# A change to a kernel

A Trainium2 kernel in raw Bass. Each change is traced through the code before it is run; then its result is given, and at the end why.

## The inputs

From the reference program:

~~~python
D_MODEL = 1024
BATCH = 1
SEQ = 512
DEPTH = 1
DEC_BATCH = 8
DEC_SEQ = 16
PAST_LEN = 256
CHUNK = 64
N_META = 16
META_CHUNK = -1
Q_BLOCK = 128
D_CONV = D_MODEL
CONV_W = 3
N_HEADS = 8
D_QK = 64
D_V = 2 * D_QK
D_ATTN = N_HEADS * D_V
PROJ_SIZES = (D_CONV, D_CONV, D_CONV, N_HEADS * 2 * D_QK, N_HEADS * 2 * D_QK, D_ATTN, D_MODEL, D_MODEL)
PROJ_SPLITS = (D_CONV, 2 * D_CONV, 3 * D_CONV, 3 * D_CONV + N_HEADS * 2 * D_QK, 3 * D_CONV + N_HEADS * 4 * D_QK, 3 * D_CONV + N_HEADS * 4 * D_QK + D_ATTN, 3 * D_CONV + N_HEADS * 4 * D_QK + D_ATTN + D_MODEL)
D_PROJ = 3 * D_CONV + N_HEADS * 4 * D_QK + D_ATTN + 2 * D_MODEL
N_GROUPS = 4
EXP_PER_GROUP = 8
N_EXPERTS = N_GROUPS * EXP_PER_GROUP
TOP_K_INNER = 2
D_EXPERT = D_MODEL // 4
ALPHA = (2.0 * DEPTH) ** 0.25
BETA = (8.0 * DEPTH) ** -0.25
LN_EPS = 1e-5
RMS_EPS = 1e-5
kernel_name = 'hybrid_conv_diffattn_hmoe_stream_step'
_drawn_inputs = setup_inputs
def setup_inputs(seed: int = 0) -> dict:
    key = jax.random.key(seed)
    ks = jax.random.split(key, 24)
    nrm = jax.random.normal
    f32 = jnp.float32
    return {
        'x_prompt': nrm(ks[0], (BATCH, SEQ, D_MODEL), f32),
        'x_sample': nrm(ks[1], (DEC_BATCH, DEC_SEQ, D_MODEL), f32),
        'cache_k': nrm(ks[2], (DEPTH, DEC_BATCH, N_META + PAST_LEN, N_HEADS, 2 * D_QK), f32),
        'cache_v': nrm(ks[3], (DEPTH, DEC_BATCH, N_META + PAST_LEN, N_HEADS, D_V), f32),
        'state_conv': nrm(ks[4], (DEPTH, DEC_BATCH, CONV_W - 1, D_CONV), f32),
        'meta_tokens': nrm(ks[5], (N_META, D_MODEL), f32),
        'w_in': nrm(ks[6], (DEPTH, D_MODEL, D_PROJ), f32) * D_MODEL ** -0.5,
        'conv_w': nrm(ks[7], (DEPTH, CONV_W, D_CONV), f32) * CONV_W ** -0.5,
        'lambda_qk': nrm(ks[8], (DEPTH, 4, D_QK), f32) * 0.1,
        'subln_g': 1.0 + 0.02 * nrm(ks[9], (DEPTH, D_V), f32),
        'w_branch': nrm(ks[10], (DEPTH, 2, D_CONV, D_MODEL), f32) * D_CONV ** -0.5,
        'w_out': nrm(ks[11], (DEPTH, D_MODEL, D_MODEL), f32) * (D_MODEL ** -0.5 * BETA),
        'ln1_g': 1.0 + 0.02 * nrm(ks[12], (DEPTH, D_MODEL), f32),
        'ln1_b': 0.02 * nrm(ks[13], (DEPTH, D_MODEL), f32),
        'w_group': nrm(ks[14], (DEPTH, D_MODEL, N_GROUPS), f32) * D_MODEL ** -0.5,
        'b_group': 0.01 * nrm(ks[15], (DEPTH, N_GROUPS), f32),
        'w_router': nrm(ks[16], (DEPTH, D_MODEL, N_EXPERTS), f32) * D_MODEL ** -0.5,
        'b_router': 0.01 * nrm(ks[17], (DEPTH, N_EXPERTS), f32),
        'w_gate_up': nrm(ks[18], (DEPTH, N_EXPERTS, D_MODEL, 2 * D_EXPERT), f32) * D_MODEL ** -0.5,
        'w_down': nrm(ks[19], (DEPTH, N_EXPERTS, D_EXPERT, D_MODEL), f32) * (D_EXPERT ** -0.5 * BETA),
        'ln2_g': 1.0 + 0.02 * nrm(ks[20], (DEPTH, D_MODEL), f32),
        'ln2_b': 0.02 * nrm(ks[21], (DEPTH, D_MODEL), f32),
    }
def setup_inputs(seed=0):
    import zlib
    import numpy as np
    out = dict(_drawn_inputs(seed))
    spreads = {}
    factors = {'subln_g': 6.148, 'b_group': 174.034, 'b_router': 8.0, 'ln2_g': 25.573, 'ln2_b': 23.831}
    for name, (base, spread) in spreads.items():
        noise = np.random.default_rng([zlib.crc32(name.encode()), seed]).standard_normal(out[name].shape)
        drawn = base * np.exp(spread * noise) if base else spread * noise
        out[name] = jnp.asarray(drawn.astype(out[name].dtype))
    for name, factor in factors.items():
        out[name] = (out[name] * factor).astype(out[name].dtype)
    return out
~~~

## The kernel

This version passes the check below. Parts that the changes do not touch are left out, as marked.

~~~python
from contextlib import ExitStack
import concourse.bass as bass
import numpy as np
from concourse import mybir
F32 = mybir.dt.float32
F32R = mybir.dt.float32r
U32 = mybir.dt.uint32
I32 = mybir.dt.int32
ALU = mybir.AluOpType
ACT = mybir.ActivationFunctionType
AX = mybir.AxisListType
P = 128
D = 1024
KT = D // P
META, SEQ, STREAMS, NEW, PAST = 16, 512, 8, 16, 256
SAMPLE = STREAMS * NEW
T = META + SEQ + SAMPLE
TOK = SEQ + SAMPLE
HALF = T // 2
TB = TOK // P
# ... lines 21 to 25 left out
LAM_INIT = 0.2
ALPHA = 2.0 ** 0.25
EPS = 1e-5
# ... lines 29 to 34 stand in the diff
ROUND = 1.5 * 2 ** 23
NONE = 1 << 15
COL = {"h": 0, "bg": D, "cg": 2 * D, "q": 3 * D, "k": 4 * D, "v": 5 * D, "gc": 6 * D, "ga": 7 * D}
UNITS = ["h", "cg", "bg", "gc", "ga", "k", "v", "q"]
NU = len(UNITS)
C_ID, C_SPREAD, C_MASK, C_UPPER = 0, 128, 384, 640
C_GROUP, C_EXPERT, C_BLOCK, C_FIRST, C_SIGN, C_TOKEN, C_COLUMN = 768, 800, 832, 848, 880, 881, 892
C_END = C_COLUMN + P
def constants():
# ... lines 44 to 46 left out
    for g in range(2):
        for r in range(P):
            s, q = 4 * g + r // 32, r % 16
            c[r, C_SPREAD + P * g + 16 * s + q] = 1.0
            c[r, C_MASK + P * g:C_MASK + P * (g + 1)] = np.where(row // 16 == s, 0.0, MASKED)
# ... lines 52 to 61 left out
def wait(eng, sem, value):
    if not isinstance(value, int) or value > 0:
        eng.wait_ge(sem, value)
def slab(nc, ctx, name, floats):
    base = (nc.sbuf_base + 31) // 32 * 32
    ctx.enter_context(nc.sbuf_tensor(name, [P, floats], F32))
    return lambda name, shape, dt, at: nc.alloc_sbuf_tensor_at(name, shape, dt, offset=base + 4 * at)
def project_and_attend(nc, d, keep):
    with ExitStack() as ctx:
        sb = lambda name, shape, dt=F32: ctx.enter_context(nc.sbuf_tensor(name, shape, dt))
        pb = lambda name, shape: ctx.enter_context(nc.psum_tensor(name, shape, F32))
        sem = lambda name: ctx.enter_context(nc.semaphore(name))
# ... lines 74 to 76 left out
        w_hi, w_lo = sb("w_hi", [P, 2, KT, P], F32R), sb("w_lo", [P, 2, KT, P], F32R)
# ... lines 78 to 101 left out
        x_rows = [buf[:, 8 * n:8 * n + 8, :].rearrange("p a b -> p (a b)") for buf in (k_cache, v_cache) for n in range(2)]
# ... lines 103 to 107 left out
        square, root, ones, eps, gain = sb("square", [P, TOK]), sb("root", [P, TOK]), sb("ones", [P, P]), sb("eps", [P, 1]), sb("gain", [P, 2])
# ... lines 109 to 114 left out
        ident = const[:, C_ID:C_ID + P]
# ... lines 116 to 121 left out
        s = {n: sem("a_" + n) for n in names}
        x_in = [sem(f"a_x_in{b}") for b in range(TB)]
        w_in_sem = [sem("a_w_in0"), sem("a_w_in1")]
        gate_stored = [sem("a_gate_stored0"), sem("a_gate_stored1")]
        gate_in = [sem("a_gate_in0"), sem("a_gate_in1")]
        evicted = [sem("a_evicted0"), sem("a_evicted1")]
# ... lines 128 to 217 left out
        def _(pe):
# ... lines 219 to 303 left out
            def turn_cache(i, f):
                if f % 2 == 0:
                    bank, full, free, n = bank_t, "t_full", "t_free", fill_t(i, f // 2)
                else:
                    bank, full, free, n = bank_o, "o_full", "o_free", fill_o(i, f // 2) + 1
# ... lines 309 to 437 left out
        def _(act):
# ... lines 439 to 510 left out
            def take_turned(i, b):
                act.wait_ge(s["t_full"], fill_t(i, T_PROMPT + b) + 1)
                act.copy(mixT[:, 0:b + 1, P * b:P * (b + 1)], bank_t[:, 0:P * (b + 1)].rearrange("p (t q) -> p t q", q=P))
                cols = slice(P * b, P * (b + 1))
                act.copy(mixT_meta[0:32, cols], meta_T[b]).then_inc(s["t_free"], 1)
# ... lines 516 to 519 left out
            def take_rows(i, n):
                if n == 0:
                    wait(act, s["kv_stored"], 96 * i)
                rows = (k_rows, v_rows)[n]
# ... lines 524 to 633 left out
        def _(v):
# ... lines 635 to 637 left out
                v.tensor_tensor(w_lo[:, u % 2], w_raw[:, u % 2], w_hi[:, u % 2].bitcast(F32), ALU.subtract).then_inc(s["split_lo"], 1)
# ... lines 639 to 674 left out
            def evict_cg(i):
# ... lines 676 to 687 left out
                for t in (2, 1, 0):
                    tap = taps[:, bass.ds(i, 1), t:t + 1].rearrange("p a b -> p (a b)")
                    to = conv[:, SEQ:TOK].rearrange("p (s q) -> p s q", q=NEW)
# ... lines 691 to 749 left out
            def take_turned(i, b):
                v.wait_ge(s["t_free"], fill_t(i, T_PROMPT + b) + 1)
                cols = slice(P * b, P * (b + 1))
                v.tensor_tensor(mixT_meta[32:64, cols], meta_T[b], mixT_meta[0:32, cols].bitcast(F32),
                                ALU.subtract).then_inc(s["mix_meta_lo"], 1)
                v.tensor_copy(mixT_meta[64:96, cols], mixT_meta[0:32, cols].bitcast(F32)).then_inc(s["mix_meta_copied"], 1)
# ... lines 756 to 765 left out
            def norm(i):
# ... lines 767 to 770 left out
                v.scalar_tensor_tensor(y, y, gain[:, 1:2], root[:], ALU.mult, ALU.mult).then_inc(s["normed"], 1)
            def split_conv():
                for k in range(KT):
                    v.wait_ge(s["yc_hi_done"], k + 1)
                    v.tensor_tensor(x_lo[:, k, 0:TOK], yc[:, k], x_hi[:, k, 0:TOK].bitcast(F32), ALU.subtract).then_inc(s["yc_lo_done"], 1)
            def split_head(k):
                v.wait_ge(s["ya_hi_done"], k + 1)
                v.tensor_tensor(ya_lo[:, k], ya[:, k], ya_hi[:, k].bitcast(F32), ALU.subtract).then_inc(s["ya_lo_done"], 1)
            def evict_branch(br, m, par):
                n = BRANCH[br] + m
                v.wait_ge(s["gate_ready"], KT * br + m + 1)
                for half in range(2):
                    cols = slice(TOK // 2 * half, TOK // 2 * (half + 1))
                    v.wait_ge(s["half_done"], 2 * n + half + 1)
                    to = one(yc, m, cols) if br == 0 else gated[:, cols]
                    v.tensor_tensor(to, bank_u[half][:, 0:TOK // 2], gate[:, par, cols], ALU.mult).then_inc(evicted[half], 1)
            def norm_and_evict(i):
# ... lines 788 to 797 left out
                v.scalar_tensor_tensor(y, y, gain[:, 1:2], root[:], ALU.mult, ALU.mult).then_inc(s["normed"], 1)
# ... lines 799 to 853 left out
            def second_branch(q, par, end):
# ... lines 855 to 859 left out
                if end:
                    v.wait_ge(s["gate_ready"], 2 * KT)
                    for half in range(2):
# ... lines 863 to 866 left out
                        v.tensor_tensor(one(yc, m, cols), gated[:, cols], one(yc, m, cols), ALU.add).then_inc(s["merged_done"], 1)
                        v.wait_ge(s["merged_hi"], m + half + 1)
                        v.tensor_tensor(one(x_lo, m, cols), one(yc, m, cols), one(x_hi, m, cols).bitcast(F32), ALU.subtract)
# ... lines 870 to 872 left out
                v.tensor_tensor(one(yc, m), gated, one(yc, m), ALU.add).then_inc(s["merged_done"], 1)
                v.wait_ge(s["merged_hi"], m + 1)
                v.tensor_tensor(one(x_lo, m), one(yc, m), one(x_hi, m).bitcast(F32), ALU.subtract)
            turns(v, body, second_branch)
def route(nc, d, keep):
    with ExitStack() as ctx:
        sb = lambda name, shape, dt=F32: ctx.enter_context(nc.sbuf_tensor(name, shape, dt))
        sem = lambda name: keep["sem"]("r_" + name)
        m_hi, m_lo, const, h = keep["x_hi"], keep["x_lo"], keep["const"], keep["h"]
        eid, hot, over, expd, weights, soft = keep["eid"], keep["hot"], keep["over"], keep["expd"], keep["weights"], keep["soft"]
        ident = const[:, C_ID:C_ID + P]
        up, down = keep["up_raw"][0], keep["down_raw"][0]
        w_raw = [keep["w_out_raw"][:, k, :] for k in range(2)]
        w_raw += keep["w_out_late"] + [up[:, 2 * k:2 * k + 2, :].rearrange("p a n -> p (a n)") for k in range(3)]
# ... lines 887 to 898 stand in the diff
        ones = sb("ones1", [P, P])
        above_count, spare_f = sb("above_count", [1, EXPERTS, TB - 1]), sb("spare_f", [1, 1])
        column, choice_id = keep["column"], sb("choice_id", [P, 2 * TB])
        work, rank = sb("work", [P, 2, 2, EXPERTS]), sb("rank", [P, 2, TB])
        place, of_block = sb("place", [P, TB, 2, P]), sb("of_block", [P, TB, 2, 2 * EXPERTS])
        empty = sb("empty", [P, 2 * EXPERTS])
        choice, token = keep["choice"], keep["token"]
        ps = keep["ps"]
# ... lines 907 to 922 stand in the diff
            for k in range(2, 4):
                sp.dma_start(x_rows[:, k - 2], d["x_prompt"][0, P * (k - 2):P * (k - 1), :]).then_inc(x_loaded[k - 2], 16)
# ... lines 925 to 934 stand in the diff
            sp.wait_ge(split_lo, KT)
# ... lines 936 to 942 stand in the diff
                sp.dma_start(d["h_rows"][P * b:P * (b + 1), :], h[:, b, :]).then_inc(h_stored[b % 2], 16)
            sp.wait_ge(h_ready, 2 * TB)
            sp.dma_start(d["h_rows"][P * (TB - 1):TOK, :], h[:, TB - 1, :]).then_inc(h_stored[(TB - 1) % 2], 16)
            load_expert(1)
            sp.dma_start(keep["ln2_g"], d["ln2_g"].to_broadcast((P, D))).then_inc(keep["ln2_in"], 16)
# ... lines 948 to 958 stand in the diff
                        pe.matmul(out, m_hi[:, k, rows], w_hi[:, k, cols], start=(k == 0), stop=False)
                        pe.matmul(out, m_lo[:, k, rows], w_hi[:, k, cols], start=False, stop=False)
# ... lines 961 to 985 stand in the diff
                          start=(b == 0), stop=True, skip_group_check=True)
                out = bank_c[:, EXPERTS * (b + 1):EXPERTS * (TB + 1)].rearrange("p (t e) -> p t e", e=EXPERTS)
                pe.matmul(out, ones[:], both[:, b:b + 1, :].to_broadcast((P, TB - b, EXPERTS)),
                          start=False, stop=True, skip_group_check=True).then_inc(prefixed, 1)
            def table(b):
                pe.wait_ge(placed, 2 * (b + 1))
                if b < TB - 1:
                    pe.wait_ge(blocks_placed, b + 1)
                for n in range(2):
                    last = pe.matmul(bank_table[:, 0:2 * EXPERTS], place[:, b, n, :], of_block[:, b, n, :],
                                     start=(b == 0 and n == 0), stop=(b == TB - 1 and n == 1))
                if b == TB - 1:
                    last.then_inc(table_done, 1)
# ... lines 999 to 1027 stand in the diff
                act.wait_ge(w_loaded[k], 16)
                act.copy(w_hi[:, k], w_raw[k]).then_inc(split_hi, 1)
# ... lines 1030 to 1048 stand in the diff
            for x in range(2):
                act.copy(down_hi[:, 0, x, :], down_raw[:, x, :]).then_inc(keep["down_hi_done"], 1)
            act.wait_ge(shifted_ready, TB)
            act.activation(expd[:], shifted[:], ACT.Exp).then_inc(exp_done, 1)
            act.wait_ge(weights_ready, 1)
            act.activation(keep["diag_alpha"], ident, ACT.Copy, scale=ALPHA)
            for b in range(TB):
# ... lines 1056 to 1062 stand in the diff
                for n in range(2):
                    for x, which in enumerate((TB * n + b, b)):
# ... lines 1065 to 1075 stand in the diff
            for j in range(2):
                g.indirect_dma_start(out=keep["rows"][:, j, :], out_offset=None, in_=d["h_rows"],
                                     in_offset=bass.IndirectOffsetOnAxis(ap=token[:, j:j + 1], axis=0),
                                     bounds_check=TOK - 1, oob_is_err=False).then_inc(rows_in[j], 16)
        def vector(v):
            for k in range(KT):
# ... lines 1082 to 1129 stand in the diff
                v.max_index(idx8[:], top8[:], masked[:])
                v.tensor_tensor(shifted[:, b, 4:5], top8[:, 1:2], top8[:, 0:1], ALU.subtract).then_inc(shifted_ready, 1)
                v.drain()
                v.tensor_copy(picks[:, b, :], idx8[:, 0:2]).then_inc(picked, 1)
                v.drain()
                for n in range(2):
                    v.tensor_scalar(hot[:, n, b, :], const[:, C_EXPERT:C_EXPERT + EXPERTS], picks[:, b, n:n + 1], None, ALU.is_equal)
                v.drain()
                v.tensor_tensor(both[:, b, :], hot[:, 0, b, :], hot[:, 1, b, :], ALU.add).then_inc(both_ready, 1)
            def select(b0, b1):
                n = b1 - b0
                v.wait_ge(prefixed, b1)
                ahead = bank_c[:, EXPERTS * b0:EXPERTS * b1].rearrange("p (a b e) -> p a b e", a=1, e=EXPERTS).to_broadcast((P, 2, n, EXPERTS))
                v.tensor_tensor(work[:, :, 0:n, :], hot[:, :, b0:b1, :], ahead, ALU.mult)
                v.drain()
                v.tensor_reduce(rank[:, :, b0:b1], work[:, :, 0:n, :], AX.X, ALU.add)
                v.drain()
# ... lines 1147 to 1165 stand in the diff
            v.drain()
            v.tensor_tensor(soft[:, 2, :], soft[:, 0, :], soft[:, 1, :], ALU.mult)
            v.drain()
            v.reciprocal(weights[:, 0, :], soft[:, 2, :])
# ... lines 1170 to 1174 left out
            v.scalar_tensor_tensor(token[:, 0:EXPERTS], bank_table[:, EXPERTS:2 * EXPERTS], -1.0, empty[:, EXPERTS:2 * EXPERTS], ALU.add, ALU.add).then_inc(token_ready, 1)
            v.scalar_tensor_tensor(choice[:, 0:EXPERTS], bank_table[:, 0:EXPERTS], -1.0, empty[:, 0:EXPERTS], ALU.add, ALU.add)
            v.tensor_copy(over[:], bank_c[:, 0:EXPERTS * (TB + 1)].rearrange("p (b e) -> p b e", e=EXPERTS))
            v.drain()
            v.tensor_tensor(above_count[:], over[0:1, TB:TB + 1, :].rearrange("p a e -> p e a").to_broadcast((1, EXPERTS, TB - 1)),
                            const[0:1, C_FIRST + 1:C_FIRST + TB].rearrange("p (a x) -> p a x", a=1).to_broadcast((1, EXPERTS, TB - 1)), ALU.is_gt)
            v.drain()
            v.tensor_reduce(spare_f[:], above_count[:], AX.XY, ALU.add)
# ... lines 1183 to 1185 left out
            for x in range(3):
                t = slice(2 * x, 2 * x + 2)
                v.wait_ge(keep["up_hi_done"], x + 1)
                v.tensor_tensor(up_lo[:, t, :], keep["up_raw"][0][:, t, :], up_hi[:, t, :].bitcast(F32), ALU.subtract).then_inc(keep["up_lo_done"], 1)
        return {"sync": sync, "tensor": tensor, "scalar": scalar, "gpsimd": gpsimd, "vector": vector}
def run_experts(nc, d, keep):
    with ExitStack() as ctx:
        sb = lambda name, shape, dt=F32: ctx.enter_context(nc.sbuf_tensor(name, shape, dt))
        sem = lambda name: keep["sem"]("e_" + name)
        const, eid = keep["const"], keep["eid"]
        ident = const[:, C_ID:C_ID + P]
        up_raw, down_raw, (up_hi, up_lo), (down_hi, down_lo) = keep["up_raw"], keep["down_raw"], keep["up_parts"], keep["down_parts"]
        rows, y_rows = keep["rows"], keep["y_rows"]
# ... lines 1199 to 1205 left out
        two = lambda n: [sem(n + "0"), sem(n + "1")]
        rows_in, y_stored = keep["rows_in"], two("y_stored")
        up_in, down_in, up_hi_done, up_lo_done, down_hi_done, down_lo_done = (
            keep[n] for n in ("up_in", "down_in", "up_hi_done", "up_lo_done", "down_hi_done", "down_lo_done"))
        (up_used, down_used, x_turned, x_hi_done, x_lo_done,
         silu_done, act_done, a_turned, a_hi_done, a_lo_done, y_taken) = (sem(n) for n in (
             "up_used", "down_used", "x_turned",
             "x_hi_done", "x_lo_done", "silu_done", "act_done", "a_turned", "a_hi_done", "a_lo_done", "y_taken"))
        spare_laid, spare_table, spare_ready = (sem(n) for n in ("spare_laid", "spare_table", "spare_ready"))
# ... lines 1215 to 1226 left out
        free = y_rows[:].rearrange("p a n -> p (a n)")
        cut = lambda at, n: free[:, at:at + n]
        place = cut(0, 2 * TB * P).rearrange("p (n b c) -> p n b c", n=2, c=P)
# ... lines 1230 to 1245 left out
        def sync(sp):
            def body(j, n, par, first, left):
# ... lines 1248 to 1257 left out
                wait(sp, up_lo_done, 4 * j - 4)
                sp.dma_start(up_raw[par][:].rearrange("p (a b) n -> p a (b n)", b=2), up).then_inc(up_in[par], 16)
                wait(sp, down_lo_done, 2 * j - 2)
# ... lines 1261 to 1267 left out
        def gpsimd(g):
            def gather(j):
                wait(g, x_turned, 2 * (j - 1))
# ... lines 1271 to 1290 left out
        def tensor(pe):
            def turn_rows(j, n, par):
                pe.wait_ge(rows_in[par], 16 * (n + 1))
                for half in range(2):
                    wait(pe, x_lo_done, 2 * j - 1 + half)
                    for k in range(4):
                        kk = 4 * half + k
# ... lines 1298 to 1366 left out
        def scalar(act):
            def split_up(j, n, par, parts=range(4)):
                act.wait_ge(up_in[par], 16 * (n + 1))
                for x in parts:
                    wait(act, up_used, 4 * j - 3 + x)
                    act.copy(up_hi[:, 2 * x:2 * x + 2, :], up_raw[par][:, 2 * x:2 * x + 2, :]).then_inc(up_hi_done, 1)
# ... lines 1373 to 1414 left out
        def vector(v):
            def split_up(j, par, parts=range(4)):
                for x in parts:
                    v.wait_ge(up_hi_done, 4 * j + x + 1)
                    s = slice(2 * x, 2 * x + 2)
                    v.tensor_tensor(up_lo[:, s, :], up_raw[par][:, s, :], up_hi[:, s, :].bitcast(F32), ALU.subtract).then_inc(up_lo_done, 1)
# ... lines 1421 to 1506 left out
def combine(nc, d, keep):
    with ExitStack() as ctx:
        sb = lambda name, shape, dt=F32: ctx.enter_context(nc.sbuf_tensor(name, shape, dt))
        sem = lambda name: keep["sem"]("c_" + name)
        h = keep["h"]
        ln_g, ln_b, small_in = keep["ln2_g"], keep["ln2_b"], keep["ln2_in"]
        diag, diag_alpha = keep["diag"], keep["diag_alpha"]
        stats, mv, scratch, eps = keep["stats2"], keep["mv2"], keep["scratch2"], keep["eps2"]
# ... lines 1515 to 1517 left out
        summed, var_ready, root_done, taken, scaled, rescaled, y_ready, last_ready, y_stored = (sem(n) for n in (
            "summed", "var_ready", "root_done", "taken", "scaled", "rescaled", "y_ready", "last_ready", "y_stored"))
        halves = [slice(512 * x, 512 * (x + 1)) for x in range(2)]
# ... lines 1521 to 1560 left out
        def vector(v):
# ... lines 1562 to 1568 left out
            def center(b):
                y = picked[:, b, 0, :]
                if b < LAST:
                    v.scalar_tensor_tensor(y, bank_y[b % 4], mv[:, b, 0:1], ln_g, ALU.subtract, ALU.mult).then_inc(taken, 1)
                else:
                    for cols in halves:
                        v.scalar_tensor_tensor(y[:, cols], bank_y[b % 4][:, cols], mv[:, b, 0:1], ln_g[:, cols], ALU.subtract, ALU.mult)
                v.wait_ge(root_done, b + 1)
                v.reciprocal(scratch[:, b, 1:2], scratch[:, b, 0:1])
                v.drain()
                if b < LAST:
                    v.sem_inc(scaled, 1)
                else:
                    for cols in halves:
                        v.scalar_tensor_tensor(y[:, cols], y[:, cols], scratch[:, b, 1:2], ln_b[:, cols], ALU.mult, ALU.add).then_inc(last_ready, 1)
# ... lines 1584 to 1588 left out
def program(nc, d):
    with ExitStack() as ctx:
        sb = lambda name, shape, dt=F32: ctx.enter_context(nc.sbuf_tensor(name, shape, dt))
        x_place = slab(nc, ctx, "x_slab", 2 * KT * T)
        x_hi, x_lo = x_place("x_hi", [P, KT, T], F32R, 0), x_place("x_lo", [P, KT, T], F32R, KT * T)
        keep = {"x_hi": x_hi, "x_lo": x_lo, "const": sb("const_sb", [P, C_COLUMN]), "yc": sb("yc", [P, KT, TOK]), "ya": sb("ya", [P, KT, TOK]),
                "weights": sb("weights", [P, 2, TB]), "soft": sb("soft", [P, 3, TB]), "expd": sb("expd", [P, TB, 8]), "eid": sb("eid", [1, SPARE + 1], I32),
                "choice": sb("choice", [P, BLOCKS], U32), "token": sb("token", [P, BLOCKS], U32)}
# ... lines 1597 to 1600 left out
        sem = lambda name: ctx.enter_context(nc.semaphore(name))
# ... lines 1602 to 1606 left out
        free = keep["ya"][:].rearrange("p k t -> p (k t)")
        keep["w_out_late"] = [free[:, D * k:D * (k + 1)] for k in range(3)]
        keep.update(ln2_g=free[:, 0:D], ln2_b=free[:, D:2 * D], ln2_in=sem("ln2_in"))
        late = free[:, 3 * D:5 * D]
        small = sb("small2", [P, TB * 18 + 1])
        keep.update(diag=late[:, 0:2 * TB * P].rearrange("p (b n c) -> p b n c", b=TB, n=2), diag_alpha=late[:, 2 * TB * P:2 * TB * P + P],
                    diag_ready=sem("diag_ready"), spare_counted=sem("spare_counted"), sem=sem,
                    stats2=small[:, 0:12 * TB].rearrange("p (b x) -> p b x", b=TB), mv2=small[:, 12 * TB:14 * TB].rearrange("p (b x) -> p b x", b=TB),
                    scratch2=small[:, 14 * TB:18 * TB].rearrange("p (b x) -> p b x", b=TB), eps2=small[:, 18 * TB:18 * TB + 1])
        project_and_attend(nc, d, keep)
        banks = ctx.enter_context(nc.psum_tensor("banks", [P, 8 * 512], F32))
        keep["ps"] = lambda x, n=1: banks[:, 512 * x:512 * (x + n)]
        keep["rows_in"] = [sem("rows_in0"), sem("rows_in1")]
        with nc.sbuf_tensor("hot", [P, 2, TB, EXPERTS], F32) as hot, nc.sbuf_tensor("over", [P, TB + 1, EXPERTS], F32) as over, \
                nc.sbuf_tensor("column", [P, P], F32) as column, \
                nc.sbuf_tensor("first_up", [P, KT, 512], F32) as up, nc.sbuf_tensor("first_down", [P, 2, D], F32) as down, \
                nc.sbuf_tensor("w_hi_space", [P, KT * D], F32R) as w_hi, nc.sbuf_tensor("w_lo_space", [P, KT * D], F32R) as w_lo:
# ... lines 1624 to 1667 left out
    for name, shape in OUTPUTS.items():
# ... lines 1669 to 1672 left out
~~~

## The check

Each version is built for the chip and then run in the instruction-level simulator with its race detector on. The run must end, and the outputs must be finite and agree with the reference within bounds. A version can fail by a data race, a semaphore race, a deadlock, NaN or inf, wrong values, a read of memory that it has not written, or a refusal by the build. The simulator fills memory that was never written with NaN and refuses most reads of bytes that still belong to an earlier tile.

## Change 1, to the kernel above

~~~diff
--- before.py
+++ after.py
@@ -29,6 +29,7 @@
 SCALE = 64 ** -0.5
 MASKED = -1e30
 EXPERTS, PER_GROUP, GROUPS = 32, 8, 4
+ROUTED, ROUTED_AT = 8 + EXPERTS, 8
 DE = 256
 SPARE = (2 * TOK) // (P + 1)
 BLOCKS = EXPERTS + SPARE
@@ -887,12 +888,14 @@
         w_hi, w_lo = (keep[n][:].rearrange("p (k n) -> p k n", n=D) for n in ("w_hi_space", "w_lo_space"))
         x_rows = sb("rx_rows", [P, 2, D])
         free = keep["ya"][:].rearrange("p k t -> p (k t)")
-        pre, hT = free[:, 0:2 * D].rearrange("p (b n) -> p b n", n=D), free[:, 2 * D:3 * D].rearrange("p (k c) -> p k c", k=KT)
+        pre, preT = free[:, 0:2 * D].rearrange("p (b n) -> p b n", n=D), free[:, 2 * D:3 * D].rearrange("p (k c) -> p k c", k=KT)
         ln_g, ln_b = free[:, 3 * D:4 * D], free[:, 4 * D:5 * D]
-        w_router, b_router = sb("w_router_sb", [P, KT, 36]), sb("b_router_sb", [P, 36])
-        stats, mv, scratch, eps = sb("stats", [P, 12]), sb("mv", [P, 2]), sb("scratch1", [P, 4]), sb("eps1", [P, 1])
-        logits = sb("logits", [P, EXPERTS])
-        group8, top8, idx8 = sb("group8", [P, 8]), sb("top8", [P, 8]), sb("idx8", [P, 8], U32)
+        w_router, b_router, ln_rows = sb("w_router_sb", [P, KT, ROUTED]), sb("b_router_sb", [P, ROUTED]), sb("ln_rows", [2 * KT, P])
+        w_scaled = sb("w_scaled", [P, KT, ROUTED])
+        folded, fold_in = sb("folded", [P, 2, ROUTED]), sb("fold_in", [P, 2, ROUTED])
+        stats, mv, root, rstd, eps = sb("stats", [P, 12]), sb("mv", [P, TB, 2]), sb("root1", [P, TB]), sb("rstd", [P, TB]), sb("eps1", [P, 1])
+        raw_logits, logits = sb("raw_logits", [P, ROUTED]), sb("logits", [P, ROUTED])
+        top8, idx8 = sb("top8", [P, 8]), sb("idx8", [P, 8], U32)
         group_f, picks = sb("group_f", [P, 1]), sb("picks", [P, TB, 2])
         masked, both = sb("masked", [P, EXPERTS]), sb("both", [P, TB, EXPERTS])
         shifted = sb("shifted", [P, TB, 8])
@@ -907,16 +910,21 @@
         bank = [[ps(0), ps(1)], [ps(6), ps(5)]]
         bank_h, bank_l, bank_c = [ps(2), ps(3)], ps(4), ps(7)
         bank_table = bank[1][0]
-        tile_logits = lambda b: bank_l[:, 64 * b:64 * b + 36] if b < TB - 1 else bank_h[0][:, 0:36]
+        tile_logits = lambda b: bank_l[:, 64 * b:64 * b + ROUTED] if b < TB - 1 else bank_h[0][:, 0:ROUTED]
+        weighted_bias = place[:].rearrange("p b n c -> p (b n c)")[:, 0:KT * ROUTED].rearrange("p (k n) -> p k n", k=KT)
         w_loaded, rows_in = keep["w_out_in"], keep["rows_in"]
         x_loaded, h_stored = ([sem(f"{n}{x}") for x in range(2)] for n in ("x_loaded", "h_stored"))
-        small_in, split_hi, split_lo, out_done, taken = (sem(n) for n in ("small_in", "split_hi", "split_lo", "out_done", "taken"))
-        var_ready, root_done, h_ready, h_turned, h_taken, logits_done, logits_taken = (sem(n) for n in (
-            "var_ready", "root_done", "h_ready", "h_turned", "h_taken", "logits_done", "logits_taken"))
+        small_in, split_hi, split_lo, strip_done, pre_ready = (sem(n) for n in ("small_in", "split_hi", "split_lo", "strip_done", "pre_ready"))
+        var_ready, root_done, rstd_ready, h_ready, pre_turned, turned_taken, logits_done, logits_taken = (sem(n) for n in (
+            "var_ready", "root_done", "rstd_ready", "h_ready", "pre_turned", "turned_taken", "logits_done", "logits_taken"))
+        centered, rescaled = sem("centered"), sem("rescaled")
+        halves = [slice(512 * x, 512 * (x + 1)) for x in range(2)]
+        ln_turned, fold_ready, fold_done = sem("ln_turned"), sem("fold_ready"), sem("fold_done")
+        ln_columns = bank_c[:, 2 * ROUTED:2 * ROUTED + 2 * KT]
         picked, shifted_ready, both_ready, prefixed, blocks_placed, placed, table_done, token_ready, consts_done = (sem(n) for n in (
             "picked", "shifted_ready", "both_ready", "prefixed", "blocks_placed", "placed", "table_done", "token_ready", "consts_done"))
         exp_done, weights_ready = sem("exp_done"), sem("weights_ready")
-        SMALL = 16 * 7
+        SMALL = 16 * 9
         def sync(sp):
             for k in range(5, KT):
                 sp.dma_start(w_raw[k], d["w_out"][0, P * k:P * (k + 1), :]).then_inc(w_loaded[k], 16)
@@ -925,10 +933,12 @@
             sp.dma_start(column[:], d["const"][:, C_COLUMN:C_END]).then_inc(small_in, 16)
             sp.dma_start(ln_g, d["ln1_g"].to_broadcast((P, D))).then_inc(small_in, 16)
             sp.dma_start(ln_b, d["ln1_b"].to_broadcast((P, D))).then_inc(small_in, 16)
-            sp.dma_start(b_router[:, 0:4], d["b_group"].to_broadcast((P, 4))).then_inc(small_in, 16)
-            sp.dma_start(b_router[:, 4:36], d["b_router"].to_broadcast((P, 32))).then_inc(small_in, 16)
-            sp.dma_start(w_router[:, :, 0:4], d["w_group"][0].rearrange("(k p) n -> p k n", p=P)).then_inc(small_in, 16)
-            sp.dma_start(w_router[:, :, 4:36], d["w_router"][0].rearrange("(k p) n -> p k n", p=P)).then_inc(small_in, 16)
+            sp.dma_start(b_router[:, 0:GROUPS], d["b_group"].to_broadcast((P, GROUPS))).then_inc(small_in, 16)
+            sp.dma_start(b_router[:, ROUTED_AT:ROUTED], d["b_router"].to_broadcast((P, EXPERTS))).then_inc(small_in, 16)
+            sp.dma_start(w_router[:, :, 0:GROUPS], d["w_group"][0].rearrange("(k p) n -> p k n", p=P)).then_inc(small_in, 16)
+            sp.dma_start(w_router[:, :, ROUTED_AT:ROUTED], d["w_router"][0].rearrange("(k p) n -> p k n", p=P)).then_inc(small_in, 16)
+            for x, name in enumerate(("ln1_g", "ln1_b")):
+                sp.dma_start(ln_rows[KT * x:KT * (x + 1), :], d[name].rearrange("o (k p) -> (o k) p", p=P)).then_inc(small_in, 16)
             def load_expert(e):
                 sp.dma_start(keep["up_raw"][e][:].rearrange("p (a b) n -> p a (b n)", b=2), d["w_gate_up"][0, e].rearrange("(a p b) n -> p a (b n)", p=P, b=2)).then_inc(keep["up_in"][e], 16)
                 sp.dma_start(keep["down_raw"][e][:], d["w_down"][0, e].rearrange("(k p) n -> p k n", p=P)).then_inc(keep["down_in"][e], 16)
@@ -936,7 +946,7 @@
             load_expert(0)
             for b in range(2, TB):
                 src = d["x_prompt"][0, P * b:P * (b + 1), :] if b < QB else d["x_sample"].rearrange("s q d -> (s q) d")
-                sp.wait_ge(taken, b - 1)
+                sp.wait_ge(pre_ready, 2 * (b - 1))
                 sp.dma_start(x_rows[:, b % 2], src).then_inc(x_loaded[b % 2], 16)
             for b in range(TB - 1):
                 sp.wait_ge(h_ready, 2 * (b + 1))
@@ -948,11 +958,21 @@
             sp.dma_start(keep["ln2_b"], d["ln2_b"].to_broadcast((P, D))).then_inc(keep["ln2_in"], 16)
         def tensor(pe):
             def out_rows(b):
-                wait(pe, taken, b - 1)
+                wait(pe, pre_ready, 2 * (b - 1))
+                rows = slice(P * b, P * (b + 1))
                 for k in range(KT):
-                    if k == 6 and b > 0:
-                        turn_h(b - 1)
-                    rows = slice(P * b, P * (b + 1))
+                    if b == 0 and k == 6:
+                        turn_ln()
+                    if b == 1 and k == 2:
+                        fold()
+                    if b > 1 and k == 1:
+                        prefix(b - 2)
+                    if b > 0 and k == 3:
+                        turn(b - 1, 0)
+                        turn(b - 1, 1)
+                    if b > 0 and k == 6:
+                        router(b - 1, 0)
+                        router(b - 1, 1)
                     strips = [(bank[b % 2][x][:], slice(512 * x, 512 * (x + 1))) for x in range(2)]
                     pe.wait_ge(split_hi, k + 1)
                     for out, cols in strips:
@@ -961,25 +981,51 @@
                     pe.wait_ge(split_lo, k + 1)
                     for out, cols in strips:
                         last = pe.matmul(out, m_hi[:, k, rows], w_lo[:, k, cols], start=False, stop=(k == KT - 1))
-                last.then_inc(out_done, 1)
-            def turn_h(b):
-                wait(pe, h_taken, 2 * b)
-                for half in range(2):
-                    pe.wait_ge(h_ready, 2 * b + half + 1)
-                    for k in range(4):
-                        kk = 4 * half + k
-                        last = pe.transpose(bank_h[half][:, P * k:P * (k + 1)], h[:, b, P * kk:P * (kk + 1)], ident)
-                    last.then_inc(h_turned, 1)
-            def router(b):
-                if b == 0:
-                    pe.wait_ge(small_in, SMALL)
-                elif b < TB - 1:
+                        if k == KT - 1:
+                            last.then_inc(strip_done, 1)
+            def out_rows_by_strip(b):
+                wait(pe, pre_ready, 2 * (b - 1))
+                rows = slice(P * b, P * (b + 1))
+                for x in range(2):
+                    out, cols = bank[b % 2][x][:], slice(512 * x, 512 * (x + 1))
+                    for k in range(KT):
+                        if x == 0 and k == 1:
+                            prefix(b - 2)
+                        if x == 0 and k == 3:
+                            turn(b - 1, 0)
+                            turn(b - 1, 1)
+                        if x == 0 and k == 6:
+                            router(b - 1, 0)
+                            router(b - 1, 1)
+                        if x == 1 and k == 5:
+                            prefix(b - 1)
+                        if x == 1 and k == 6:
+                            turn(b, 0)
+                        pe.matmul(out, m_hi[:, k, rows], w_hi[:, k, cols], start=(k == 0), stop=False)
+                        pe.matmul(out, m_lo[:, k, rows], w_hi[:, k, cols], start=False, stop=False)
+                        last = pe.matmul(out, m_hi[:, k, rows], w_lo[:, k, cols], start=False, stop=(k == KT - 1))
+                    last.then_inc(strip_done, 1)
+            def turn_ln():
+                pe.wait_ge(small_in, SMALL)
+                pe.transpose(ln_columns, ln_rows[:], ident[0:2 * KT, 0:2 * KT]).then_inc(ln_turned, 1)
+            def fold():
+                pe.wait_ge(fold_ready, 1)
+                pe.matmul(bank_c[:, 0:2 * ROUTED], ones[:], fold_in[:].rearrange("p x n -> p (x n)"), start=True, stop=True).then_inc(fold_done, 1)
+            def turn(b, half):
+                wait(pe, turned_taken, 2 * b)
+                pe.wait_ge(pre_ready, 2 * b + half + 1)
+                for k in range(4):
+                    kk = 4 * half + k
+                    last = pe.transpose(bank_h[half][:, P * k:P * (k + 1)], pre[:, b % 2, P * kk:P * (kk + 1)], ident)
+                last.then_inc(pre_turned, 1)
+            def router(b, half):
+                if half == 0 and 0 < b < TB - 1:
                     pe.wait_ge(logits_taken, b)
-                for k in range(KT):
-                    if k % 4 == 0:
-                        pe.wait_ge(h_taken, 2 * b + k // 4 + 1)
-                    last = pe.matmul(tile_logits(b), hT[:, k, :], w_router[:, k, :], start=(k == 0), stop=(k == KT - 1))
-                last.then_inc(logits_done, 1)
+                pe.wait_ge(turned_taken, 2 * b + half + 1)
+                for k in range(4 * half, 4 * half + 4):
+                    last = pe.matmul(tile_logits(b), preT[:, k, :], w_scaled[:, k, :], start=(k == 0), stop=(k == KT - 1))
+                if half == 1:
+                    last.then_inc(logits_done, 1)
             def prefix(b):
                 pe.wait_ge(both_ready, b + 1)
                 pe.matmul(bank_c[:, EXPERTS * b:EXPERTS * (b + 1)], const[:, C_UPPER:C_UPPER + P], both[:, b, :],
@@ -999,29 +1045,23 @@
             def keep_busy(n):
                 for _ in range(n):
                     pe.matmul(ps(5), w_lo[:, KT - 1, 0:P], w_lo[:, KT - 1, 0:512], start=True, stop=True)
-            for b in range(TB):
+            for b in range(TB - 1):
                 out_rows(b)
-                if b > 0:
-                    router(b - 1)
-                if b == 0:
-                    pe.wait_ge(consts_done, 1)
-                if b > 1:
-                    prefix(b - 2)
-            pe.wait_ge(taken, TB - 1)
+            out_rows_by_strip(TB - 1)
+            router(TB - 1, 0)
             table(0)
             table(1)
-            keep_busy(9)
-            turn_h(TB - 1)
-            router(TB - 1)
-            keep_busy(5)
-            prefix(TB - 2)
+            keep_busy(1)
+            turn(TB - 1, 1)
+            keep_busy(2)
+            router(TB - 1, 1)
             table(2)
-            keep_busy(6)
+            table(3)
+            keep_busy(11)
             prefix(TB - 1)
             keep_busy(4)
-            table(TB - 2)
             table(TB - 1)
-            keep_busy(22)
+            keep_busy(19)
             keep["keep_busy"] = keep_busy
         def scalar(act):
             for k in range(KT):
@@ -1030,19 +1070,32 @@
             up_raw, down_raw, (up_hi, _), (down_hi, _) = keep["up_raw"][0], keep["down_raw"][0], keep["up_parts"], keep["down_parts"]
             def split_up(x):
                 act.copy(up_hi[:, 2 * x:2 * x + 2, :], up_raw[:, 2 * x:2 * x + 2, :]).then_inc(keep["up_hi_done"], 1)
+            def take_turned(b, half):
+                act.wait_ge(pre_turned, 2 * b + half + 1)
+                wait(act, logits_done, b)
+                act.copy(preT[:, 4 * half:4 * half + 4, :], bank_h[half][:].rearrange("p (k c) -> p k c", k=4)).then_inc(turned_taken, 1)
+            def take_root(b):
+                act.wait_ge(var_ready, b + 1)
+                act.activation(root[:, b:b + 1], mv[:, b, 1:2], ACT.Sqrt, bias=eps[:, 0:1], scale=1.0).then_inc(root_done, 1)
+            def rescale(b):
+                act.wait_ge(rstd_ready, b + 1)
+                for x, cols in enumerate(halves):
+                    act.wait_ge(centered, 2 * b + x + 1)
+                    act.activation(h[:, b, cols], h[:, b, cols], ACT.Copy, scale=rstd[:, b:b + 1]).then_inc(rescaled, 1)
             act.wait_ge(consts_done, 1)
-            for b in range(TB):
-                if b == TB - 1:
-                    act.wait_ge(out_done, TB)
-                    act.wait_ge(keep["up_in"][0], 16)
-                    split_up(0)
-                    split_up(1)
-                act.wait_ge(var_ready, b + 1)
-                act.activation(scratch[:, 0:1], mv[:, 1:2], ACT.Sqrt, bias=eps[:, 0:1], scale=1.0).then_inc(root_done, 1)
-                for half in range(2):
-                    act.wait_ge(h_turned, 2 * b + half + 1)
-                    wait(act, logits_done, b)
-                    act.copy(hT[:, 4 * half:4 * half + 4, :], bank_h[half][:].rearrange("p (k c) -> p k c", k=4)).then_inc(h_taken, 1)
+            for b in range(TB - 1):
+                take_root(b)
+                take_turned(b, 0)
+                take_turned(b, 1)
+                rescale(b)
+            take_turned(TB - 1, 0)
+            act.wait_ge(strip_done, 2 * TB)
+            act.wait_ge(keep["up_in"][0], 16)
+            split_up(0)
+            take_turned(TB - 1, 1)
+            take_root(TB - 1)
+            rescale(TB - 1)
+            split_up(1)
             split_up(2)
             split_up(3)
             act.wait_ge(keep["down_in"][0], 16)
@@ -1056,7 +1109,7 @@
                 for n in range(2):
                     last = act.activation(keep["diag"][:, b, n, :], ident, ACT.Copy, scale=weights[:, n, b:b + 1])
             last.then_inc(keep["diag_ready"], 1)
-            act.activation(scratch[:, 2:3], scratch[:, 0:1], ACT.Silu)
+            act.activation(root[:, 0:1], rstd[:, 0:1], ACT.Silu)
         def gpsimd(g):
             def blocks(b):
                 g.wait_ge(picked, b + 1)
@@ -1065,11 +1118,17 @@
                         last = g.tensor_scalar(of_block[:, b, n, EXPERTS * x:EXPERTS * (x + 1)], const[:, C_EXPERT:C_EXPERT + EXPERTS],
                                                picks[:, b, n:n + 1], choice_id[:, which:which + 1], ALU.is_equal, ALU.mult)
                 last.then_inc(blocks_placed, 1)
-            for b in range(TB - 2):
+            def add_bias(b):
+                for x, cols in enumerate(halves):
+                    g.wait_ge(rescaled, 2 * b + x + 1)
+                    g.tensor_tensor(h[:, b, cols], h[:, b, cols], ln_b[:, cols], ALU.add).then_inc(h_ready, 1)
+            g.wait_ge(small_in, SMALL)
+            for b in range(TB - 1):
+                add_bias(b)
                 blocks(b)
-            g.wait_ge(out_done, TB)
+            g.wait_ge(strip_done, 2 * TB)
             g.memset(keep["rows"][:], 0.0)
-            blocks(TB - 2)
+            add_bias(TB - 1)
             g.wait_ge(h_stored[0], 48)
             g.wait_ge(h_stored[1], 32)
             g.wait_ge(token_ready, 1)
@@ -1082,48 +1141,75 @@
                 v.wait_ge(split_hi, k + 1)
                 v.tensor_tensor(w_lo[:, k], w_raw[k], w_hi[:, k].bitcast(F32), ALU.subtract).then_inc(split_lo, 1)
             v.memset(ones[:], 1.0)
-            v.memset(group8[:], MASKED)
             v.memset(shifted[:], 0.0)
             v.tensor_scalar(choice_id[:], const[:, C_TOKEN:C_TOKEN + 2 * TB], 1.0, None, ALU.add)
             v.memset(keep["eps2"], EPS)
             v.memset(eps[:], EPS).then_inc(consts_done, 1)
             v.wait_ge(small_in, SMALL)
-            halves = [slice(512 * x, 512 * (x + 1)) for x in range(2)]
+            def fold():
+                v.memset(b_router[:, GROUPS:ROUTED_AT], MASKED)
+                v.memset(w_scaled[:], 0.0)
+                v.memset(weighted_bias, 0.0)
+                v.drain()
+                v.wait_ge(ln_turned, 1)
+                for cols in (slice(0, GROUPS), slice(ROUTED_AT, ROUTED)):
+                    shape = (P, KT, cols.stop - cols.start)
+                    for x, to in enumerate((w_scaled[:], weighted_bias)):
+                        v.tensor_tensor(to[:, :, cols], w_router[:, :, cols], ln_columns[:, KT * x:KT * (x + 1)].rearrange("p (k a) -> p k a", a=1).to_broadcast(shape), ALU.mult)
+                v.drain()
+                v.tensor_reduce(fold_in[:, 0, :], w_scaled[:].rearrange("p k n -> p n k"), AX.X, ALU.add)
+                v.tensor_reduce(fold_in[:, 1, :], weighted_bias.rearrange("p k n -> p n k"), AX.X, ALU.add)
+                v.drain()
+                v.sem_inc(fold_ready, 1)
+            def take_fold():
+                v.wait_ge(fold_done, 1)
+                v.tensor_scalar(folded[:, 0, :], bank_c[:, 0:ROUTED], -1.0, None, ALU.mult)
+                v.tensor_tensor(folded[:, 1, :], bank_c[:, ROUTED:2 * ROUTED], b_router[:], ALU.add)
+                v.drain()
+            def add_rows(b, x):
+                cols = halves[x]
+                v.wait_ge(strip_done, 2 * b + x + 1)
+                v.scalar_tensor_tensor(pre[:, b % 2, cols], x_rows[:, b % 2, cols], ALPHA, bank[b % 2][x][:], ALU.mult, ALU.add).then_inc(pre_ready, 1)
+            def count_rows(b, x):
+                v.bn_stats(stats[:, 6 * x:6 * x + 6], pre[:, b % 2, halves[x]])
+            def variance(b):
+                v.drain()
+                v.bn_aggr(mv[:, b, :], stats[:]).then_inc(var_ready, 1)
+            def invert(b):
+                v.wait_ge(root_done, b + 1)
+                v.reciprocal(rstd[:, b:b + 1], root[:, b:b + 1]).then_inc(rstd_ready, 1)
+                v.drain()
+            def center(b, x):
+                cols = halves[x]
+                v.scalar_tensor_tensor(h[:, b, cols], pre[:, b % 2, cols], mv[:, b, 0:1], ln_g[:, cols], ALU.subtract, ALU.mult).then_inc(centered, 1)
             def norm(b):
-                v.wait_ge(out_done, b + 1)
                 v.wait_ge(x_loaded[b % 2], 16 * (b // 2 + 1))
-                p = pre[:, b % 2, :]
-                for strip, cols in enumerate(halves):
-                    last = v.scalar_tensor_tensor(p[:, cols], x_rows[:, b % 2, cols], ALPHA, bank[b % 2][strip][:], ALU.mult, ALU.add)
-                last.then_inc(taken, 1)
-                v.drain()
-                for x, cols in enumerate(halves):
-                    v.bn_stats(stats[:, 6 * x:6 * x + 6], p[:, cols])
-                v.drain()
-                v.bn_aggr(mv[:], stats[:]).then_inc(var_ready, 1)
-                v.drain()
-                for cols in halves:
-                    v.scalar_tensor_tensor(p[:, cols], p[:, cols], mv[:, 0:1], ln_g[:, cols], ALU.subtract, ALU.mult)
-                v.wait_ge(root_done, b + 1)
-                v.reciprocal(scratch[:, 1:2], scratch[:, 0:1])
-                v.drain()
-                for cols in halves:
-                    v.scalar_tensor_tensor(h[:, b, cols], p[:, cols], scratch[:, 1:2], ln_b[:, cols], ALU.mult, ALU.add).then_inc(h_ready, 1)
+                for x in range(2):
+                    add_rows(b, x)
+                v.drain()
+                for x in range(2):
+                    count_rows(b, x)
+                variance(b)
+                v.drain()
+                center(b, 0)
+                invert(b)
+                center(b, 1)
             def pick(b):
                 v.wait_ge(logits_done, b + 1)
-                v.tensor_tensor(group8[:, 0:GROUPS], tile_logits(b)[:, 0:GROUPS], b_router[:, 0:GROUPS], ALU.add)
-                v.tensor_tensor(logits[:], tile_logits(b)[:, GROUPS:GROUPS + EXPERTS], b_router[:, GROUPS:GROUPS + EXPERTS], ALU.add).then_inc(logits_taken, 1)
-                v.drain()
-                v.max(top8[:], group8[:])
-                v.drain()
-                v.max_index(idx8[:], top8[:], group8[:])
-                v.tensor_tensor(shifted[:, b, 0:GROUPS], group8[:, 0:GROUPS], top8[:, 0:1].to_broadcast((P, GROUPS)), ALU.subtract)
+                v.scalar_tensor_tensor(raw_logits[:], folded[:, 0, :], mv[:, b, 0:1], tile_logits(b), ALU.mult, ALU.add).then_inc(logits_taken, 1)
+                v.drain()
+                v.scalar_tensor_tensor(logits[:], raw_logits[:], rstd[:, b:b + 1], folded[:, 1, :], ALU.mult, ALU.add)
+                v.drain()
+                v.max(top8[:], logits[:, 0:8])
+                v.drain()
+                v.max_index(idx8[:], top8[:], logits[:, 0:8])
+                v.tensor_tensor(shifted[:, b, 0:GROUPS], logits[:, 0:GROUPS], top8[:, 0:1].to_broadcast((P, GROUPS)), ALU.subtract)
                 v.drain()
                 v.tensor_copy(group_f[:], idx8[:, 0:1])
                 v.drain()
                 v.tensor_scalar(masked[:], const[:, C_GROUP:C_GROUP + EXPERTS], group_f[:, 0:1], MASKED, ALU.not_equal, ALU.mult)
                 v.drain()
-                v.tensor_tensor(masked[:], masked[:], logits[:], ALU.add)
+                v.tensor_tensor(masked[:], masked[:], logits[:, ROUTED_AT:ROUTED], ALU.add)
                 v.drain()
                 v.max(top8[:], masked[:])
                 v.drain()
@@ -1147,19 +1233,35 @@
                 for b in range(b0, b1):
                     for x in range(2):
                         v.tensor_scalar(place[:, b, x, :], column[:], rank[:, x, b:b + 1], None, ALU.is_equal).then_inc(placed, 1)
+            fold()
             norm(0)
-            for b in range(1, TB):
+            take_fold()
+            pick(0)
+            for b in range(1, TB - 1):
                 norm(b)
-                if b > 1:
-                    select(b - 2, b - 1)
-                pick(b - 1)
-            pick(TB - 1)
+                pick(b)
+                select(b - 1, b)
+            last = TB - 1
+            v.wait_ge(x_loaded[last % 2], 16 * (last // 2 + 1))
+            add_rows(last, 0)
+            v.drain()
+            count_rows(last, 0)
+            select(last - 1, last)
+            add_rows(last, 1)
+            v.drain()
+            count_rows(last, 1)
+            variance(last)
+            v.drain()
+            center(last, 0)
+            invert(last)
+            center(last, 1)
+            pick(last)
             b = TB - 1
             for n in range(2):
                 for x, which in enumerate((TB * n + b, b)):
                     v.tensor_scalar(of_block[:, b, n, EXPERTS * x:EXPERTS * (x + 1)], const[:, C_EXPERT:C_EXPERT + EXPERTS],
                                     picks[:, b, n:n + 1], choice_id[:, which:which + 1], ALU.is_equal, ALU.mult)
-            select(TB - 2, TB)
+            select(TB - 1, TB)
             v.wait_ge(exp_done, 1)
             v.tensor_reduce(soft[:, 0, :], expd[:, :, 0:GROUPS], AX.X, ALU.add)
             v.tensor_scalar(soft[:, 1, :], expd[:, :, 4], 1.0, None, ALU.add)
~~~

### Trace

1. The hunks, in order.
- Constants: `ROUTED` = 40, `ROUTED_AT` = 8.
- Allocations: `preT` replaces `hT` at `free[2D:3D]`. New are `w_scaled`, `folded`, `fold_in`, `ln_rows`, `root`, `rstd` and per-block `mv`; logits grow to 40 columns.
- Semaphores: `strip_done` and `pre_ready` replace `out_done` and `taken`. New are `rstd_ready`, `centered`, `rescaled`, `ln_turned`, `fold_ready` and `fold_done`. `ln_columns` is `bank_c[:, 80:96]`. `SMALL` = 144.
- sync: padded router loads, two `ln_rows` loads, and a wait on `pre_ready`.
- tensor: `turn_ln`, `fold`, `turn`, and `router` by halves; `prefix` and `table` move; the last block runs by strips; the `consts_done` wait goes.
- scalar: `take_turned`, `take_root`, and `rescale` in place on `h`.
- gpsimd: `add_bias` reads `ln_b`, writes `h` and increments `h_ready`; `blocks` now runs for 0..3 in the loop.
- vector: fold, a split norm, `pick(b)` before `select(b - 1, b)`, and a last block written out.

2. Does `SMALL` match? Nine loads now use `small_in`: column, `ln_g`, `ln_b`, four router loads and two `ln_rows` loads. That is 16 * 9 = 144, so it closes.

3. Are the padding columns 4..7 defined? `w_scaled` and `weighted_bias` are memset to 0, and `b_router[:, GROUPS:ROUTED_AT]` to -1e30. The multiplies skip columns 4..7 of `w_router`, which no load wrote. `folded[:, 1]` there is -1e30, so the max over 8 columns cannot pick padding. The algebra rstd*(pre·gW - mean*sum gW) + sum bW + b equals the old logits. This closes.

4. Fold ordering. PE runs `turn_ln` in block 0 at k=6 after `small_in`. Vector waits `ln_turned` and increments `fold_ready`; PE folds in block 1 at k=2; vector waits `fold_done` after `norm(0)`. `norm(0)` needs only `strip_done` 2 and `root_done` 1, so there is no cycle. `ones` was written before `fold_ready`, which replaces the dropped `consts_done` wait. The transpose takes [16,128] with a 16x16 identity to [128,16], which is legal. `prefix(0)` waits `both_ready` 1, after `take_fold` has read the bank. This closes.

5. Buffer reuse, middle block b=2. `out_rows(2)` waits `pre_ready` 2, so bank pair 0 has been read. `x_rows` reloads on the same value. `turn(2, 0)` waits `turned_taken` 4 and `pre_ready` 5. `take_turned` waits `logits_done` 2 before overwriting `preT`. `router(2, 0)` waits `logits_taken` 2, which keeps PE off `bank_l` during `pick(1)`. `pre[:, 0]` is rewritten at b=4 after `strip_done` 9, and PE issued `turn(2)` long before that; matmuls complete in program order by the Trainium skill (TensorE page). This closes.

6. Last block. `turn(4, 0)` waits `pre_ready` 9, from `add_rows(4, 0)`. `select(3, 4)` waits `prefixed` 4, from `prefix(3)` in strip 1 at k=5, which needs `both_ready` 4, already given by `pick(3)`. `add_rows(4, 1)` waits `strip_done` 10. `router(4, 0)` writes ps(2) after `turned_taken` 9. `table(3)` needs `placed` 8 and `blocks_placed` 4; gpsimd gives the latter after `rescaled` 8. `keep_busy` writes ps(5), last read by `add_rows(3, 1)`, which is `pre_ready` 8 and was waited on in `turn(3, 1)`. There is no deadlock.

7. Does the new order `pick(b)` then `select(b - 1, b)` keep PE out of `bank_c` during the read? `select(0, 1)` reads `bank_c[:, 0:32]` after `pick(1)` has raised `both_ready` to 2. `prefix(1)`, in `out_rows(3)` after k=0, writes columns 32 onward of the same bank and waits only `both_ready` 2. `out_rows(3)` waited `pre_ready` 4, from `norm(1)`, before that select. No wait orders the select's read before `prefix(1)`. The old loop put `select(b-2, b-1)` before `pick(b-1)`, so `both_ready` carried that order. Pairs `prefix(2)`/`select(1, 2)` and `prefix(3)`/`select(2, 3)` are open likewise. The bytes are disjoint, but the Trainium skill (PSUM page) says a TensorE write and a VectorE access on one bank and quadrant collide even at disjoint columns. This is an unordered bank conflict; PE may well arrive later in practice.

8. Who may overwrite `ln_b` while gpsimd reads it? `ln_b` is `free[:, 4 * D:5 * D]` of `ya`. In `program`, `late = free[:, 3 * D:5 * D]`; `diag` is `late[:, 0:1280]` and `diag_alpha` is `late[:, 1280:1408]`. So `ln_b` columns 0..255 lie under `diag`, and 256..383 under `diag_alpha`. Before the change, vector read `ln_b` and later reached `weights_ready` in its own stream.

9. Now `add_bias(TB - 1)` reads `ln_b[:, 0:512]` on gpsimd, after `strip_done` 10, a memset and `rescaled` 9. Scalar writes with `act.activation(keep["diag_alpha"], ident, ...)` after `shifted_ready` 5 and `weights_ready` 1, both from vector. Is there a path from the gpsimd read to that write? The add increments `h_ready`, which only sync waits on, leading to `h_stored` and the `ln2` loads. Scalar's waits on `up_in[0]` and `down_in[0]` concern `load_expert(0)`, issued earlier. Vector's chain meets gpsimd only through `blocks_placed` 4, incremented before the memset and the add. A few vector lines near `weights_ready` are left out, but they are unchanged, and `h_ready` had no cross-engine producer for them to need. No printed edge orders the read before the write, so the same bytes are read and written unordered.

10. Other aliases. `ln2_g` and `ln2_b` load over `pre` after `h_ready` 10. That follows `rescaled` 10, which scalar issues after `take_turned(4, 1)` waited `pre_turned` 10, so the PE reads are done. `ln_g` under `diag` is read by vector before `weights_ready`. `h` passes vector to scalar to gpsimd through `centered` and `rescaled`. All close.

11. Weighing. No deadlock, unwritten read or arithmetic fault was found. Two unordered sets remain: `prefix(b)` against `select(b - 1, b)` in `bank_c`, met first, and the byte overlap of gpsimd's last `ln_b` read with scalar's `diag_alpha` and `diag` writes. The second needs no bank rule, and its missing edge holds on every schedule even where timing separates the accesses. The forecast is that the race detector reports a data race.

Verdict before the run: it fails with a data race (chance of passing: 14 in 100).

### Result

The version failed with a data race.

~~~text
PsumBankConflict: PSUM bank conflict (core 0): PE WRITE(banks) and the earlier DVE READ(banks) both use PSUM bank 7, partitions 0-31, and nothing orders them: the earlier instruction is DVE instruction #893 and engine PE is only synchronized with DVE instructions through #892.
Prior Instruction I-9045 : DVE TensorTensor wait:S[r_prefixed]>=1 out=[dt.float32@work_set:[[128, 128], [64, 2], [1, 32]]] in=[dt.float32@hot_set:[[320, 128], [160, 2], [1, 32]], dt.float32@banks_set+3584:[[4096, 128], [0, 2], [1, 32]]] op=AluOpType.mult 
Current Instruction I-5231 :  PE Matmult wait:S[r_both_ready]>=2 out=[dt.float32@banks_set+3616:[[4096, 128], [1, 32]]] in=[dt.float32@both_set+32:[[160, 128], [1, 32]], dt.float32@const_sb_set+640:[[892, 128], [1, 128]]] start_tensor_calc=False stop_tensor_calc=True tile_size=(128, 128) tile_position=(0, 0) 
~~~

## Trying a fix

Step 7 found this: DVE #893 is `select(0, 1)` reading bank 7, I-5231 is `prefix(1)`, and `r_both_ready` 2 orders PE only through #892. `prefix(b)` should also wait `placed` 2b. Step 9's `ln_b` overlap is mended by an `h_ready` wait before `diag_alpha`.

~~~diff
--- before.py
+++ after.py
@@ -1029,4 +1029,5 @@
             def prefix(b):
                 pe.wait_ge(both_ready, b + 1)
+                wait(pe, placed, 2 * b)
                 pe.matmul(bank_c[:, EXPERTS * b:EXPERTS * (b + 1)], const[:, C_UPPER:C_UPPER + P], both[:, b, :],
                           start=(b == 0), stop=True, skip_group_check=True)
@@ -1105,4 +1106,5 @@
             act.activation(expd[:], shifted[:], ACT.Exp).then_inc(exp_done, 1)
             act.wait_ge(weights_ready, 1)
+            act.wait_ge(h_ready, 2 * TB)
             act.activation(keep["diag_alpha"], ident, ACT.Copy, scale=ALPHA)
             for b in range(TB):
~~~

Each `select` raises `placed` twice after its drained bank read, so counts 2, 4, 6 and 8 order every earlier read before `prefix(b)`. Those selects need only earlier routers and prefixes, so no cycle forms. `h_ready` 10 needs only earlier scalar work and orders both the last bias read and the finished `h` before `diag_ready`. The remaining risk is a further conflict after the first stop, in left-out aliases or later phases. Chance of passing: 82 in 100.

The patched version passed the check.

The run bears out the two waits together and tests neither alone; the patched version was not run on a chip. The patch cures the bank fault. PE now also waits for the `place` writes, and scalar for the last bias add; a semaphore on the select's multiply would do. "`h_ready` 10 needs only earlier scalar work" is false: it also needs gpsimd's adds, and gpsimd waits for `small_in`, `picked` 4 and `strip_done` 10. None of these waits for the two scalar writes, so no cycle forms. The selects also need `x_loaded`, `strip_done` and `root_done`, through the `norm` calls before them.

## Why change 1 failed

The deciding rule is the Trainium skill's (PSUM page): two engines on one bank and quadrant collide even at disjoint columns. In the earlier kernel `select(b - 2, b - 1)` stood before `pick(b - 1)`, so the increment followed the read. The chip does not arbitrate, so an overlap in time would raise an error and can return wrong reads. A run on the chip could go wrong in this way, depending on timing (not run).

The trace in hindsight. The forecast was right. Step 7 decided it, with the very pair of the message and the protection of the old loop.

Step 4 has one false detail: "`norm(0)` needs only `strip_done` 2 and `root_done` 1". `norm` also waits for `x_loaded[0]` 16. Its conclusion stands, since that load waits for nothing in the cycle.

The second fault, steps 8 and 9, is shown by neither run. By the printed offsets and waits that race is likely. The patched version does not have it, because it adds `act.wait_ge(h_ready, 2 * TB)`. Step 9 partly rested on left-out lines and said so.

To carry over. When a consumer of a PSUM bank is moved past the increment that lets TensorE write that bank again, recheck the order by bank and quadrant, not by columns.
